# A change to a kernel

A Trainium2 kernel in raw Bass. Each change is traced through the code before it is run; then its result is given, and at the end why.

## The inputs

From the reference program:

~~~python
D_MODEL = 1024
BATCH = 1
SEQ = 1024
DEPTH = 1
DEC_BATCH = 8
DEC_SEQ = 1
PAST_LEN = 2048
PAGE_SIZE = 128
HEAD_DIM = 64
N_HEADS_SB = 8
SB_WIDTH = N_HEADS_SB * HEAD_DIM
SB_BLOCK = 128
SB_BIAS_INIT = -6.0
DIL_CONFIGS = ((128, 1), (512, 4), (2048, 16))
N_DIL_GROUPS = len(DIL_CONFIGS)
HEADS_PER_GROUP = 4
DIL_GROUP_WIDTH = HEADS_PER_GROUP * HEAD_DIM
DIL_WIDTH = N_DIL_GROUPS * DIL_GROUP_WIDTH
IN_SPLITS = (SB_WIDTH,) * 3 + (DIL_WIDTH,) * 3 + (D_MODEL,) * 2
IN_WIDTH = sum(IN_SPLITS)
ROPE_THETA = 10000.0
RMS_EPS = 1e-6
N_EXPERTS = 64
N_EXPERT_GROUPS = 8
TOPK_GROUPS = 4
TOP_K = 8
D_EXPERT = 256
D_SHARED = 256
ROUTED_SCALE = 2.5
MOE_BLOCK_PROMPT = 128
MOE_BLOCK_SAMPLE = 8
kernel_name = 'hybrid_stickbreak_dilated_moe_step'
F32 = jnp.float32
_drawn_inputs = setup_inputs
def setup_inputs(seed: int = 0) -> dict:
    key = jax.random.key(seed)
    ks = iter(jax.random.split(key, 32))
    def nrm(shape, scale=1.0):
        return jax.random.normal(next(ks), shape, jnp.float32) * scale
    def gain(shape):
        return 1.0 + nrm(shape, 0.02)
    n_pages = PAST_LEN // PAGE_SIZE
    n_used = DEC_BATCH * n_pages
    n_pool = n_used + max(1, n_used // 4)
    inp = {}
    inp['x_prompt'] = nrm((BATCH, SEQ, D_MODEL))
    inp['x_sample'] = nrm((DEC_BATCH, DEC_SEQ, D_MODEL))
    inp['cache_sb_kv'] = nrm((DEPTH, n_pool, PAGE_SIZE, 2, N_HEADS_SB, HEAD_DIM))
    inp['page_table'] = jax.random.permutation(next(ks), n_pool)[:n_used].reshape(DEC_BATCH, n_pages).astype(jnp.int32)
    for g, (win, _) in enumerate(DIL_CONFIGS):
        inp['cache_win%d_kv' % g] = nrm((DEPTH, DEC_BATCH, min(win, PAST_LEN), 2, HEADS_PER_GROUP, HEAD_DIM))
    inp['norm1_g'] = gain((DEPTH, D_MODEL))
    inp['w_in'] = nrm((DEPTH, D_MODEL, IN_WIDTH), D_MODEL ** -0.5)
    inp['qn_g'] = gain((DEPTH, HEAD_DIM))
    inp['kn_g'] = gain((DEPTH, HEAD_DIM))
    inp['sb_bias'] = SB_BIAS_INIT + nrm((DEPTH, N_HEADS_SB), 0.1)
    inp['w_br_a'] = nrm((DEPTH, SB_WIDTH, D_MODEL), SB_WIDTH ** -0.5)
    inp['w_br_b'] = nrm((DEPTH, DIL_GROUP_WIDTH, D_MODEL), DIL_GROUP_WIDTH ** -0.5)
    inp['w_out'] = nrm((DEPTH, D_MODEL, D_MODEL), D_MODEL ** -0.5)
    inp['norm2_g'] = gain((DEPTH, D_MODEL))
    inp['w_router'] = nrm((DEPTH, D_MODEL, N_EXPERTS), D_MODEL ** -0.5)
    inp['router_bias'] = nrm((DEPTH, N_EXPERTS), 0.01)
    inp['w_e_gate'] = nrm((DEPTH, N_EXPERTS, D_MODEL, D_EXPERT), D_MODEL ** -0.5)
    inp['w_e_up'] = nrm((DEPTH, N_EXPERTS, D_MODEL, D_EXPERT), D_MODEL ** -0.5)
    inp['w_e_down'] = nrm((DEPTH, N_EXPERTS, D_EXPERT, D_MODEL), D_EXPERT ** -0.5)
    inp['w_s_gate'] = nrm((DEPTH, D_MODEL, D_SHARED), D_MODEL ** -0.5)
    inp['w_s_up'] = nrm((DEPTH, D_MODEL, D_SHARED), D_MODEL ** -0.5)
    inp['w_s_down'] = nrm((DEPTH, D_SHARED, D_MODEL), D_SHARED ** -0.5)
    return inp
def setup_inputs(seed=0):
    import zlib
    import numpy as np
    out = dict(_drawn_inputs(seed))
    spreads = {}
    factors = {'qn_g': 3.554, 'kn_g': 3.178}
    for name, (base, spread) in spreads.items():
        noise = np.random.default_rng([zlib.crc32(name.encode()), seed]).standard_normal(out[name].shape)
        drawn = base * np.exp(spread * noise) if base else spread * noise
        out[name] = __import__('jax').numpy.asarray(drawn.astype(out[name].dtype))
    for name, factor in factors.items():
        out[name] = (out[name] * factor).astype(out[name].dtype)
    return out
~~~

## The kernel

This version passes the check below. Parts that the changes do not touch are left out, as marked.

~~~python
import math
from contextlib import ExitStack
import numpy as np
import concourse.bass as bass
from concourse import mybir
ALU = mybir.AluOpType
ACT = mybir.ActivationFunctionType
F32 = mybir.dt.float32
F32R = mybir.dt.float32r
I32 = mybir.dt.int32
AX_X = mybir.AxisListType.X
P = 128
D = 1024
S = 1024
# ... lines 15 to 29 left out
KC = D // P
# ... lines 31 to 35 left out
DE = 256
BLK = 160
QT = 4
# ... lines 39 to 55 left out
def build(nc, a, o):
# ... lines 57 to 74 left out
    with ExitStack() as ctx:
# ... lines 76 to 81 left out
        ident = sb("ident", [P, P])
        expert_row = sb("expert_row", [1, NBLK + 1], I32)
        slot_info = sb("slot_info", [P, NBLK, 4], I32)
        with ExitStack() as attention:
            turned = attention.enter_context(nc.sbuf_tensor("turned", [P, 20, S], F32))
            phase_project(nc, a, o, scratch, ident, turned)
            branches = ctx.enter_context(ExitStack())
            odT = branches.enter_context(nc.sbuf_tensor("odT", [P, GW // P, T], F32))
            phase_windows(nc, a, o, scratch, ident, turned, odT)
            oT = branches.enter_context(nc.sbuf_tensor("oT", [P, SBH // 2, T], F32))
            phase_stick(nc, a, o, scratch, ident, turned, oT)
# ... lines 93 to 96 left out
            phase_out_route(nc, a, o, scratch, ident, turned, expert_row, slot_info)
        phase_experts(nc, a, o, scratch, ident, expert_row, slot_info)
        phase_finish(nc, a, o, scratch)
def phase_project(nc, a, o, sc, ident, turned):
# ... lines 101 to 118 left out
    with ExitStack() as ctx:
# ... lines 120 to 169 left out
        hT_psum = sem("hT_psum")
# ... lines 171 to 192 left out
        def wait_low(eng, u):
# ... lines 194 to 196 left out
            elif c < POOL_LOW:
# ... lines 198 to 231 left out
        with nc.Block() as block:
            @block.sync
            def _(sp):
# ... lines 235 to 250 left out
                sp.dma_start(ident[:, :], a["ident"]).then_inc(ident_in, 16)
# ... lines 252 to 290 left out
            def _(pool):
# ... lines 292 to 297 left out
                for i in range(NI):
# ... lines 299 to 309 left out
                    pool.tensor_tensor(sqr[:m, :], s_, s_, ALU.mult).then_inc(sqr_ready, 1)
            @block.scalar
            def _(act):
# ... lines 313 to 332 left out
                def take_hT(t):
                    m = rows_of(t)
                    act.wait_ge(hT_psum, t + 1)
# ... lines 336 to 394 left out
            def _(dve):
# ... lines 396 to 400 left out
                def scale_x(t):
# ... lines 402 to 405 left out
                    if t >= 2:
                        dve.wait_ge(hT_psum, t - 1)
                    dve.scalar_tensor_tensor(h[:m, t % 2, :], xin[:m, t % 2, :], r, gain[:m, :], ALU.mult, ALU.mult).then_inc(h_ready, 1)
# ... lines 409 to 413 left out
                def norm(i):
# ... lines 415 to 422 left out
                    chain(dve.tensor_tensor(xh, xh, hrs[:m, :].unsqueeze(2).broadcast_to([m, 8, HD]), ALU.mult))
# ... lines 424 to 427 left out
                    chain(dve.tensor_tensor(xg, xg, gg, ALU.mult))
# ... lines 429 to 433 left out
                    dve.tensor_tensor(ropeA[:m, :].rearrange("p (h d) -> p h d", d=32), x.rearrange("p (h d) -> p h d", d=32), c3, ALU.mult)
                    dve.tensor_tensor(B[:, :, 0, :], x4[:, :, 1, :], s3, ALU.mult)
                    chain(dve.tensor_tensor(B[:, :, 1, :], x4[:, :, 0, :], s3, ALU.mult))
# ... lines 437 to 441 left out
                def score_keys(n):
# ... lines 443 to 448 left out
                    dve.tensor_tensor(prod, kbuf[:, n % NKB], q[:, s % 2, :].unsqueeze(1).broadcast_to([P, GP, SBW]),
                                      ALU.mult).then_inc(s_prod_ready, 1)
# ... lines 451 to 458 left out
                chain(dve.tensor_scalar(qkgain[:, 0, :], qkgain[:, 0, :], HD ** -0.5, None, ALU.mult))
# ... lines 460 to 474 left out
            def _(pe):
                def turn_h(t):
# ... lines 477 to 481 left out
                    for c in range(KC):
                        last = pe.transpose(pH[:, c * P:c * P + m], hv[:, c, :], ident[:m, :m])
                    last.then_inc(hT_psum, 1)
# ... lines 485 to 487 left out
                for i in range(NI + 2):
                    if i < NI:
# ... lines 490 to 495 left out
                        for c in range(KC):
# ... lines 497 to 505 left out
                            elif t == NT - 1:
# ... lines 507 to 510 left out
                    if j >= 0 and items[j]["turned"]:
# ... lines 512 to 517 left out
                        for c in range(4):
                            last = pe.transpose(pT[:, n_turned[j] % 2, c * P:(c + 1) * P],
                                                stage[:, j % NSTAGE, c * P:(c + 1) * P], ident[:, :])
                        last.then_inc(turn_psum, 1)
def phase_stick(nc, a, o, sc, ident, turned, oT):
# ... lines 523 to 526 left out
    for hp in range(SBH // 2):
        for c in range(S // QC):
            top = (c + 1) * QC // P - 1
            for kb in range(top, -1, -1):
                off = max(0, kb * P - c * QC)
                items.append(dict(hp=hp, c=c, kb=kb, off=off, first=kb == top, last=kb == 0, diag=kb * P >= c * QC,
# ... lines 533 to 551 left out
    with ExitStack() as ctx:
# ... lines 553 to 558 left out
        before = sb("before", [P, P])
# ... lines 560 to 621 left out
        with nc.Block() as block:
# ... lines 623 to 639 left out
            def _(dve):
                dve.wait_ge(consts_in, 64)
                dve.tensor_tensor(own_head[:, :], ident[:, 0:HH], ident[:, 32:32 + HH], ALU.add).then_inc(s_mask_ready, 1)
                for b in (2, 3):
                    dve.wait_ge(s_mask_ready, b - 1)
                    dve.tensor_tensor(own_head[:, :], own_head[:, :], ident[:, 32 * b:32 * b + HH], ALU.add).then_inc(s_mask_ready, 1)
                dve.wait_ge(s_mask_ready, 3)
                for i in range(-1, TICKS):
# ... lines 648 to 706 left out
                    if s is not None:
# ... lines 708 to 710 left out
                        dve.tensor_tensor(s_part[:, s % 2, :].rearrange("p (h d) -> p h d", d=HD), s_out.rearrange("p (h d) -> p h d", d=HD),
                                          own_head[:, :].unsqueeze(2).broadcast_to([P, HH, HD]), ALU.mult).then_inc(s_folded, 1)
# ... lines 713 to 715 left out
            def _(pool):
# ... lines 717 to 724 left out
                for i in range(TICKS):
                    if i < NI:
# ... lines 727 to 729 left out
                        if it["diag"]:
                            d = soft[:, i % R, :, off:off + P]
                            pool.tensor_tensor(d, d, before[:, :].unsqueeze(1).broadcast_to([P, 2, P]), ALU.mult).then_inc(soft_masked, 1)
# ... lines 733 to 745 left out
                    if 0 <= j < NI and items[j]["diag"]:
                        pool.wait_ge(prob_ready, j + 1)
                        d = prob[:, j % R, :, items[j]["off"]:items[j]["off"] + P]
                        pool.tensor_tensor(d, d, before[:, :].unsqueeze(1).broadcast_to([P, 2, P]), ALU.mult).then_inc(prob_masked, 1)
# ... lines 750 to 808 left out
            def _(pe):
# ... lines 810 to 812 left out
                for i in range(-1, TICKS):
                    j = i - 3
                    if 0 <= j < NI:
# ... lines 816 to 823 left out
                        if it["first"] and n:
                            pe.wait_ge(out_copied, n)
                        for par in range(2):
                            last = pe.matmul(pO[64 * par:64 * par + 64, off:], v[:, it["kb"], (2 * it["hp"] + par) * HD:(2 * it["hp"] + par + 1) * HD],
                                             prob[:, j % R, par, off:], start=it["first"], stop=it["last"], skip_group_check=True)
# ... lines 829 to 841 left out
                    if 0 <= j < NI:
# ... lines 843 to 849 left out
                        if not it["first"] and prev < QC:
# ... lines 851 to 887 left out
def phase_windows(nc, a, o, sc, ident, turned, odT):
# ... lines 889 to 921 left out
    with ExitStack() as ctx:
# ... lines 923 to 958 left out
        pX = ctx.enter_context(nc.psum_tensor("pX_win", [P, 512], F32))
# ... lines 960 to 1001 left out
        with nc.Block() as block:
# ... lines 1003 to 1048 left out
            def _(pe):
                def sample_values(groups):
                    for g in groups:
                        for h in range(GH):
                            for s in range(NS):
                                dst = pX[:NS, g * GW:(g + 1) * GW] if g < 2 else pO[:NS, (NI - 2) % 2, :GW]
# ... lines 1055 to 1058 left out
                for i in range(-1, STEPS):
# ... lines 1060 to 1071 left out
                    if 0 <= j < NI:
# ... lines 1073 to 1076 left out
                        for h in range(GH):
                            for k in range(nk):
                                last = pe.transpose(pT[:, (h * nk + k) * P:(h * nk + k + 1) * P], e[:, j % ER, h, k * P:(k + 1) * P], ident[:, :])
# ... lines 1080 to 1092 left out
                    if i == ZT - 1:
                        pe.wait_ge(z_ready, NU)
                        pe.transpose(pX[:NR, :P], z[:, :], ident[:, :]).then_inc(zt_psum, 1)
                    if i == ZM:
                        pe.wait_ge(se_ready, 1)
                        pe.transpose(pX[:, :NR], zt[:, :P], ident[:NR, :NR]).then_inc(e_psum, 1)
# ... lines 1099 to 1103 left out
                    for t in tile_at(i, TURN_M):
# ... lines 1105 to 1108 left out
                        for c in range(2):
                            last = pe.transpose(pM[:, c * P:c * P + m], mixed[:m, t % 2, c * P:(c + 1) * P], ident[:m, :m])
# ... lines 1111 to 1143 left out
            def _(dve):
# ... lines 1145 to 1149 left out
                def score(u):
# ... lines 1151 to 1153 left out
                    dve.tensor_tensor(prod[:, u % 2, :], keys[:, s % 2, g * GW:(g + 1) * GW], q[:, s % 2, g * GW:(g + 1) * GW], ALU.mult).then_inc(prod_ready, 1)
# ... lines 1155 to 1158 left out
                for i in range(STEPS):
                    if i < NI:
# ... lines 1161 to 1176 left out
                        dve.tensor_scalar(nmax[:, i % ER, :], packed[:, i % PR, GW:GW + GH], -1.0, None, ALU.mult).then_inc(nmax_ready, 1)
# ... lines 1178 to 1181 left out
                    if i == 0:
                        dve.wait_ge(new_in, 16)
                        chain(dve.tensor_tensor(prodn[:, :], new[:, :DW], new[:, DW:2 * DW], ALU.mult))
# ... lines 1185 to 1187 left out
                    if i == ZT:
                        dve.wait_ge(zt_psum, 1)
                        chain(dve.tensor_copy(zt[:, :P], pX[:NR, :P]))
                        dve.wait_ge(znew_back, 16)
                        chain(dve.tensor_reduce(mde[:, 0:1], zt[:, :], AX_X, ALU.max))
                        dve.tensor_scalar(smax[:, :], mde[:, 0:1], -1.0, None, ALU.mult).then_inc(smax_ready, 1)
# ... lines 1194 to 1196 left out
                    if i == EM:
                        dve.wait_ge(e_psum, 1)
                        dve.wait_ge(em_zero, 1)
                        for s in range(NS):
                            last = dve.tensor_copy(em[:, s, :, s], pX[:, s * 12:(s + 1) * 12])
                        last.then_inc(em_ready, 1)
                    if i == VNEW:
                        dve.wait_ge(mde_back, 16)
                        w3 = mden[:, :, 2:3].broadcast_to([NS, NG * GH, HD])
                        chain(dve.tensor_tensor(vnew[:, :, :].rearrange("p g (h d) -> p (g h) d", d=HD),
                                                new[:, 2 * DW:].rearrange("p (n d) -> p n d", d=HD), w3, ALU.mult))
                    if i == PACK:
                        dve.wait_ge(spv_done, 1)
                        dve.tensor_tensor(s_packed[:, 0:2, :GW], pX[:NS, :].rearrange("p (g n) -> p g n", g=2), vnew[:, 0:2, :], ALU.add)
# ... lines 1211 to 1215 left out
                    for t in tile_at(i, MIX):
# ... lines 1217 to 1219 left out
                        chain(dve.tensor_tensor(wd[:m, :, :], w, comb[:m, t % 2, :, GW + GH:], ALU.mult))
# ... lines 1221 to 1223 left out
                        dve.tensor_tensor(w, w, den[:m, :].unsqueeze(1).broadcast_to([m, NG, GH]), ALU.mult).then_inc(share_ready, 1)
                        if t >= POOL_MIXED:
                            dve.wait_ge(share_ready, t + 1)
                            dve.wait_ge(mixed_ready, t)
                            for g in range(NG):
                                last = dve.tensor_tensor(part[:m, g, :].rearrange("p (h d) -> p h d", d=HD),
                                                         comb[:m, t % 2, g, :GW].rearrange("p (h d) -> p h d", d=HD),
                                                         wg[:m, t % 2, g, :].unsqueeze(2).broadcast_to([m, GH, HD]), ALU.mult)
# ... lines 1232 to 1245 left out
            def _(pool):
# ... lines 1247 to 1256 left out
                def mix(t):
# ... lines 1258 to 1261 left out
                    for g in range(NG):
                        pool.tensor_tensor(part[:m, g, :].rearrange("p (h d) -> p h d", d=HD), comb[:m, t % 2, g, :GW].rearrange("p (h d) -> p h d", d=HD),
                                           wg[:m, t % 2, g, :].unsqueeze(2).broadcast_to([m, GH, HD]), ALU.mult).then_inc(part_step, 1)
# ... lines 1265 to 1283 left out
def phase_gate(nc, a, o, sc, turned, oT, odT):
# ... lines 1285 to 1294 left out
    with ExitStack() as ctx:
# ... lines 1296 to 1322 left out
        with nc.Block() as block:
# ... lines 1324 to 1411 left out
            def _(dve):
# ... lines 1413 to 1425 left out
                for i in range(NI):
# ... lines 1427 to 1435 left out
                    for k in range(2):
                        dve.tensor_tensor(half[:, i % 2, k, :], sig[:, i % 2, k, :], pG[:, i % 2, 2 + k, :NC], ALU.mult).then_inc(half_ready, 1)
# ... lines 1438 to 1443 left out
def phase_out_route(nc, a, o, sc, ident, turned, expert_row, slot_info):
# ... lines 1445 to 1448 left out
    FILL = E * CAP // QT
# ... lines 1450 to 1475 left out
    with ExitStack() as ctx:
# ... lines 1477 to 1496 left out
        before = sb("before_r", [P, P])
        ones = sb("ones_r", [P, P])
        earlier = sb("earlier", [P, EG, EG])
# ... lines 1500 to 1580 left out
        gu_ready = sem("h_gu_ready")
# ... lines 1582 to 1586 left out
        with nc.Block() as block:
            @block.sync
            def _(sp):
# ... lines 1590 to 1601 left out
                sp.dma_start(by_block[:EXTRA, :].rearrange("(n b) x -> b n x", n=QT), fill.unsqueeze(1).broadcast_to([FILL, QT, 2 * BLK])).then_inc(fill_out, 16)
# ... lines 1603 to 1656 left out
            def _(pe):
# ... lines 1658 to 1670 left out
                def turn(u):
# ... lines 1672 to 1675 left out
                    for c in range(KC):
                        last = pe.transpose(pT[:, c * P:c * P + m], h2[:m, u % 2, c * P:(c + 1) * P], ident[:m, :m])
# ... lines 1678 to 1701 left out
                def gate_up(i):
                    n, f = divmod(i, NF)
                    if i == 0:
                        pe.wait_ge(ws_in, 48)
                    if i < 2:
                        pe.wait_ge(x1_ready, NT)
                    else:
                        pe.wait_ge(silu_ready, i - 1)
                    for k in range(2):
                        for c in range(KC):
                            last = pe.matmul(pG[:, i % 2, k, :NC], wgu[:, k, c, f * P:(f + 1) * P], h2T[:, c, n * NC:(n + 1) * NC],
                                             start=(c == 0), stop=(c == KC - 1))
                    last.then_inc(gu_ready, 1)
                for b in range(NT + 3):
# ... lines 1716 to 1723 left out
                    if b >= NT:
                        gate_up(b - NT)
                for i in range(3, NGU - 1):
                    gate_up(i)
                pe.wait_ge(eb_ready, 1)
                pe.matmul(pR[0:1, :NBLK], eb[:NBLK, 1:2], ident[:NBLK, :NBLK], start=True, stop=True).then_inc(eb_psum, 1)
                gate_up(NGU - 1)
                pe.wait_ge(tablef_ready, 1)
                pe.transpose(pT[:, :NBLK], tablef[:, :P], ident[:NBLK, :NBLK])
                pe.transpose(pT[:, P:P + NBLK], tail_rows, ident[:NBLK, :NBLK])
                pe.transpose(pT[:, 2 * P:2 * P + NBLK], slot_weight[:, :P], ident[:NBLK, :NBLK])
                pe.transpose(pT[:, 3 * P:3 * P + NBLK], tail_weight, ident[:NBLK, :NBLK]).then_inc(table_psum, 1)
# ... lines 1736 to 1747 left out
            def _(act):
# ... lines 1749 to 1787 left out
                for i in range(NGU):
                    act.wait_ge(gu_ready, i + 1)
# ... lines 1790 to 1794 left out
            def _(dve):
# ... lines 1796 to 1808 left out
                def choose(t):
# ... lines 1810 to 1820 left out
                    chain(dve.tensor_tensor(eq[:m], eq[:m], earlier[:m], ALU.mult))
                    chain(dve.tensor_tensor(gt[:m], gt[:m], eq[:m], ALU.add))
                    chain(dve.tensor_reduce(rank[:m, :], gt[:m], AX_X, ALU.add))
                    chain(dve.tensor_scalar(gpen[:m, :], rank[:m, :], float(TOPG), -BIG, ALU.is_ge, ALU.mult))
# ... lines 1825 to 1834 left out
                    chain(dve.tensor_tensor(w[:m, t % 2, :], s, mask[:m, t % 2, :], ALU.mult))
                    chain(dve.tensor_reduce(wsum[:m, :], w[:m, t % 2, :], AX_X, ALU.add))
                    chain(dve.reciprocal(wsum[:m, :], wsum[:m, :]))
                    dve.tensor_scalar(w[:m, t % 2, :], w[:m, t % 2, :], wsum[:m, 0:1], 2.5, ALU.mult, ALU.mult).then_inc(weighted, 1)
                    dve.wait_ge(weighted, t + 1)
                def list_pairs(t):
# ... lines 1841 to 1844 left out
                    chain(dve.tensor_tensor(slot[:m, :], slot[:m, :], mask[:m, t % 2, :], ALU.mult))
                    chain(dve.max(d8[:m, :], slot[:m, :]))
                    dve.tensor_scalar(dest[:m, t * TOPK:(t + 1) * TOPK], d8[:m, :], -1.0, None, ALU.add).then_inc(dest_ready, 1)
                    for k in range(TOPK):
                        j = t * TOPK + k
                        last = dve.scalar_tensor_tensor(picked[:m, k, :], slot[:m, :], d8[:m, k:k + 1], w[:m, t % 2, :], ALU.is_equal, ALU.mult,
# ... lines 1851 to 1853 left out
                def count_blocks():
# ... lines 1855 to 1858 left out
                    chain(dve.tensor_tensor_scan(end[:, :], ones[:, :E], nblk[:, :], 0.0, ALU.mult, ALU.add))
                    past, kept, first, row, used = (eb[:, c:c + 1] for c in range(5))
# ... lines 1861 to 1863 left out
                    chain(dve.tensor_tensor(hit[:, :], hit[:, :], end[:, :], ALU.mult))
                    chain(dve.tensor_reduce(first, hit[:, :], AX_X, ALU.max))
                    chain(dve.tensor_scalar(row, past, float(CAP), -float(EXTRA), ALU.mult, ALU.add))
                    chain(dve.tensor_tensor(row, row, number[:, :], ALU.add))
                    chain(dve.tensor_tensor(row, row, first, ALU.subtract))
                    chain(dve.tensor_scalar(used, number[:, :], end[:, E - 1:E], None, ALU.is_lt))
                    chain(dve.tensor_tensor(row, row, used, ALU.mult))
# ... lines 1871 to 1874 left out
                def hidden(i):
                    n, f = divmod(i, NF)
                    dve.wait_ge(silu_ready, i + 1)
                    dve.tensor_tensor(hid[:, f, n * NC:(n + 1) * NC], silu[:, i % 2, :], up[:, i % 2, :], ALU.mult).then_inc(hid_ready, 1)
                chain(dve.memset(one_each, 1.0))
                chain(dve.tensor_tensor_scan(dummy, one_each, one_each, float(T - 1), ALU.mult, ALU.add))
# ... lines 1881 to 1890 left out
                chain(dve.tensor_tensor_scan(base[:, :], ones[:, :E], stride[:, :], float(1 - CAP * BLK), ALU.mult, ALU.add))
# ... lines 1892 to 1894 left out
                for b in range(NT + 4):
# ... lines 1896 to 1901 left out
                    if b < NT:
# ... lines 1903 to 1910 left out
                        dve.scalar_tensor_tensor(h2[:m, b % 2, :].rearrange("p (c q) -> p q c", c=KC), by_chunk(xt), rstd[:m, b:b + 1],
                                                 by_chunk(gain[:m, :]), ALU.mult, ALU.mult).then_inc(h2_ready, 1)
# ... lines 1913 to 1920 left out
                for q in range(QT):
                    dve.tensor_copy(tail_weight[:, q * (BLK - P):(q + 1) * (BLK - P)], slot_weight[:, P:])
                    last = dve.tensor_scalar(tail_rows[:, q * (BLK - P):(q + 1) * (BLK - P)], tablef[:, P:], float(QT), float(q), ALU.mult, ALU.add)
# ... lines 1924 to 1941 left out
def phase_experts(nc, a, o, sc, ident, expert_row, slot_info):
    U = TURN
    NF = DE // P
    TAIL = BLK - P
    QW = D // QT
    JC = KC // QT
    LAG = 2
    FQ = DE // QT
    assert QT * TAIL == P
    h2_quarters = sc["h2"].rearrange("t (q n) -> (t q) n", q=QT)
    x2_quarters = sc["x2"].rearrange("t (q n) -> (t q) n", q=QT)
    w_views = [a[n][0].rearrange("e (p c) f -> e p (c f)", p=P) for n in ("w_e_gate", "w_e_up", "w_e_down")]
    with ExitStack() as ctx:
        sb = lambda name, shape, dt=F32: ctx.enter_context(nc.sbuf_tensor(name, shape, dt))
        sem = sc["semaphore"]
        w = sb("w_e", [P, 2, 3, KC * DE])
        ghi = sb("w_gu_hi", [P, 2, 2, KC, DE], F32R)
        glo = sb("w_gu_lo", [P, 2, 2, KC, DE], F32R)
        whi = sb("w_e_hi", [P, 2, NF * D], F32R)
        wlo = sb("w_e_lo", [P, 2, NF * D], F32R)
        index = sb("index", [P, 2, 2], I32)
        target = sb("target", [P, 2, 4], I32)
        scale = target[:, :, :].bitcast(F32)
        rows = sb("rows", [P, 2, D])
        tail = sb("rows_tail", [P, 2, QW])
        xhi = sb("xT_hi", [P, 2, KC, P], F32R)
        xlo = sb("xT_lo", [P, 2, KC, P], F32R)
        xt = sb("xT_tail", [P, 2, KC, TAIL])
        silu = sb("silu_e", [P, DE])
        hid = sb("hid_e", [P, NF, P])
        silu_q = sb("silu_tail", [P, FQ])
        hid_q = sb("hid_tail_q", [P, FQ])
        hhi = sb("hid_hi", [P, 2, NF, P], F32R)
        hlo = sb("hid_lo", [P, 2, NF, P], F32R)
        hid_t = sb("hid_tail", [P, 2, NF, TAIL])
        y = sb("y_e", [P, D])
        y_tail = sb("y_tail", [P, QW])
        pX = ctx.enter_context(nc.psum_tensor("pX", [P, 2, 512], F32))
        pG = ctx.enter_context(nc.psum_tensor("pG_e", [P, 2, DE], F32))
        pW = ctx.enter_context(nc.psum_tensor("pW_e", [P, 512], F32))
        pH = ctx.enter_context(nc.psum_tensor("pH_e", [P, 512], F32))
        pY = ctx.enter_context(nc.psum_tensor("pY_e", [P, D], F32))
# ... lines 1984 to 1989 stand in the diff
        y_out = sem("e_y_out")
        index_ready = sem("e_index_ready")
        target_ready = sem("e_target_ready")
        x_psum = sem("e_x_psum")
        xhi_ready = sem("e_xhi_ready")
        xlo_ready = sem("e_xlo_ready")
        xt_ready = sem("e_xt_ready")
        ghi_ready = sem("e_ghi_ready")
        glo_ready = sem("e_glo_ready")
        whi_ready = sem("e_whi_ready")
        wlo_ready = sem("e_wlo_ready")
        gu_ready = sem("e_gu_ready")
        gut_ready = sem("e_gut_ready")
        silu_ready = sem("e_silu_ready")
        hid_ready = sem("e_hid_ready")
        hid_q_ready = sem("e_hid_q_ready")
        hT_psum = sem("e_hT_psum")
        hhi_ready = sem("e_hhi_ready")
        silu_q_ready = sem("e_silu_q_ready")
        hlo_ready = sem("e_hlo_ready")
        hid_t_ready = sem("e_hid_t_ready")
        y_ready = sem("e_y_ready")
        y_copied = sem("e_y_copied")
        def seen(it, j, back):
            return not isinstance(it, int) or it * U + j >= back
        with nc.Block() as block:
            def load_last(eng):
                assert T * TOPK > 2 * U * BLK
                return eng.value_load(expert_row[0:1, NBLK:NBLK + 1], min_val=1, max_val=NBLK // U - 2) + 1
            @block.sync
            def _(sp):
                def expert(it, j):
                    return sp.value_load(expert_row[0:1, bass.ds(it * U + j, 1)], min_val=0, max_val=E - 1)
                def load(e, r, k):
                    sp.dma_start(w[:, r, k, :], w_views[k][bass.ds(e, 1)].rearrange("e p n -> (e p) n")).then_inc(w_in[k][r], 16)
                def load_gate_up(it, j):
                    e = expert(it, j)
                    if seen(it, j, 2):
                        sp.wait_ge(gut_ready, it * U + (j - 1))
                        sp.nop(nofuse=True)
                        sp.wait_ge(glo_ready, it * (2 * U) + (2 * j - 2))
                    for k in range(2):
                        load(e, j % 2, k)
                def load_down(it, j):
                    e = expert(it, j)
                    if seen(it, j, 2):
                        sp.wait_ge(y_ready, it * U + (j - 1))
                    load(e, j % 2, 2)
                def body(it):
                    for j in range(U):
                        load_gate_up(it, j)
                        if seen(it, j, 1):
# ... lines 2042 to 2045 left out
                    body(it)
                load_down(last, U - 1)
            @block.gpsimd
            def _(pool):
                def gather(it, j):
                    r = j % 2
                    if seen(it, j, 2):
                        pool.wait_ge(x_psum, it * (3 * U) + 3 * (j - 1))
                    pool.tensor_copy(index[:, r, :], slot_info[:, bass.ds(it * U + j, 1), 0:2]).then_inc(index_ready, 1)
                    pool.wait_ge(index_ready, it * U + (j + 1))
                    pool.nop(nofuse=True)
                    pool.indirect_dma_start(rows[:, r, :], None, sc["h2"], bass.IndirectOffsetOnAxis(ap=index[:, r, 0:1], axis=0)).then_inc(rows_in[r], 16)
                    pool.indirect_dma_start(tail[:, r, :], None, h2_quarters, bass.IndirectOffsetOnAxis(ap=index[:, r, 1:2], axis=0)).then_inc(rows_in[r], 16)
                def aim(it, j):
                    pool.tensor_copy(target[:, j % 2, :], slot_info[:, bass.ds(it * U + j, 1), :]).then_inc(target_ready, 1)
                def scatter(it, j):
                    r = j % 2
                    pool.wait_ge(target_ready, it * U + (j + 1))
                    pool.wait_ge(y_copied, it * (2 * U) + 2 * (j + 1))
                    if seen(it, j, 1):
                        pool.wait_ge(y_out, it * (U * 32) + 32 * j)
                    pool.nop(nofuse=True)
                    pool.indirect_dma_start(sc["x2"], bass.IndirectOffsetOnAxis(ap=target[:, r, 0:1], axis=0), y[:, :], None,
                                            compute_op=ALU.add).then_inc(y_out, 16)
                    pool.indirect_dma_start(x2_quarters, bass.IndirectOffsetOnAxis(ap=target[:, r, 1:2], axis=0), y_tail[:, :], None,
                                            compute_op=ALU.add).then_inc(y_out, 16)
                def body(it, old):
                    for j in range(U):
                        gather(it, j)
                        if old is not None:
                            aim(old, j)
                            scatter(old, j)
                for it in range(LAG):
                    body(it, None)
                last = load_last(pool)
                with pool.Fori(LAG, last + 1) as it:
                    body(it, it - LAG)
                for n in range(LAG):
                    for j in range(U):
                        aim(last - (LAG - 1 - n), j)
                        scatter(last - (LAG - 1 - n), j)
                pool.wait_ge(y_out, last * (U * 32) + U * 32)
# ... lines 2088 to 2113 stand in the diff
                        pe.wait_ge(hid_q_ready, it * U + j)
                    for k in range(2):
                        pe.wait_ge(w_in[k][r], it * (U * 8) + 16 * (j // 2 + 1))
                    for c in range(KC):
                        for q in range(QT):
                            f, h = divmod(q, 2)
                            f0 = c * DE + P * h + f
# ... lines 2121 to 2126 stand in the diff
                        pe.wait_ge(hid_ready, it * U + j)
                    n = 0
                    for c in range(KC):
# ... lines 2130 to 2142 stand in the diff
                    if seen(it, j, 1):
                        pe.wait_ge(hlo_ready, it * U + j)
                        pe.wait_ge(hid_t_ready, it * U + j)
                    for f in range(NF):
                        pe.transpose(hT[:, f, :], hid[:, f, :], ident[:, :])
                    for h in range(2):
                        last = pe.matmul(gT[64 * h:64 * h + 64, :, :], hid_q[:, :], pick[:, h], start=True, stop=True)
                    last.then_inc(hT_psum, 1)
                def down(it, j):
                    r = j % 2
                    pe.wait_ge(hlo_ready, it * U + (j + 1))
                    pe.wait_ge(wlo_ready, it * U + (j + 1))
                    if seen(it, j, 1):
                        pe.wait_ge(y_copied, it * (2 * U) + 2 * j)
                    for h in range(2):
                        n = 0
                        for ht, wt in ((hhi, whi), (hhi, wlo), (hlo, whi)):
                            for f in range(NF):
# ... lines 2161 to 2166 stand in the diff
                            last = pe.matmul(pQ[q * TAIL:(q + 1) * TAIL, :QW], hid_t[:, r, f, :], w[:, r, 2, f * D + q * QW:f * D + (q + 1) * QW],
                                             start=(f == 0), stop=(f == NF - 1))
# ... lines 2169 to 2186 stand in the diff
                    r = j % 2
                    act.wait_ge(w_in[k][r], it * (U * 8) + 16 * (j // 2 + 1))
                    if seen(it, j, 2):
                        act.wait_ge(gu_ready, it * U + (j - 1))
# ... lines 2191 to 2197 stand in the diff
                def w_high(it, j):
                    r = j % 2
                    act.wait_ge(w_in[2][r], it * (U * 8) + 16 * (j // 2 + 1))
                    if seen(it, j, 2):
                        act.wait_ge(y_ready, it * U + (j - 1))
                    act.activation(whi[:, r, :], w[:, r, 2, :], ACT.Copy).then_inc(whi_ready, 1)
                def gate_tail(it, j):
                    act.wait_ge(gut_ready, it * U + (j + 1))
                    if seen(it, j, 1):
                        act.wait_ge(hid_q_ready, it * U + j)
                    act.activation(silu_q[:, :], pW[:, :FQ], ACT.Silu).then_inc(silu_q_ready, 1)
                def gate(it, j):
                    act.wait_ge(gu_ready, it * U + (j + 1))
                    if seen(it, j, 1):
                        act.wait_ge(hid_ready, it * U + j)
                    act.activation(silu[:, :], pG[:, 0, :], ACT.Silu).then_inc(silu_ready, 1)
                def hid_high(it, j):
                    r = j % 2
                    act.wait_ge(hT_psum, it * U + (j + 1))
                    if seen(it, j, 2):
                        act.wait_ge(y_ready, it * U + (j - 1))
                    act.activation(hhi[:, r, :, :], hT, ACT.Copy).then_inc(hhi_ready, 1)
                def put(it, j):
                    act.wait_ge(y_ready, it * U + (j + 1))
                    act.wait_ge(target_ready, it * U + (j + 1))
                    if seen(it, j, 1):
                        act.wait_ge(y_out, it * (U * 32) + 32 * j)
                    act.activation(y[:, :], pY[:, :], ACT.Copy, scale=scale[:, j % 2, 2:3]).then_inc(y_copied, 1)
# ... lines 2226 to 2243 stand in the diff
                    rows_high(0, 0, q)
                body(0, "first")
                last = load_last(act)
                with act.Fori(1, last) as it:
                    body(it, "middle")
                body(last, "last")
                put(last, U - 1)
            @block.vector
            def _(dve):
                def gu_low(it, j, k):
                    r = j % 2
                    dve.wait_ge(ghi_ready, it * (2 * U) + (2 * j + k + 1))
                    if seen(it, j, 2):
                        dve.wait_ge(gu_ready, it * U + (j - 1))
                    dve.tensor_tensor(glo[:, r, k, :, :].rearrange("p c f -> p (c f)"), w[:, r, k, :],
                                      ghi[:, r, k, :, :].rearrange("p c f -> p (c f)").bitcast(F32), ALU.subtract).then_inc(glo_ready, 1)
                def rows_low(it, j, q):
                    r = j % 2
                    dve.wait_ge(xhi_ready, it * (2 * U) + (2 * j + q + 1))
                    if seen(it, j, 2):
                        dve.wait_ge(gu_ready, it * U + (j - 1))
                    dve.tensor_tensor(xlo[:, r, 4 * q:4 * q + 4, :], pX[:, q, :].rearrange("p (c t) -> p c t", t=P),
# ... lines 2266 to 2288 stand in the diff
                    r = j % 2
                    dve.wait_ge(hhi_ready, it * U + (j + 1))
                    if seen(it, j, 2):
                        dve.wait_ge(y_ready, it * U + (j - 1))
                    dve.tensor_tensor(hlo[:, r, :, :], hT, hhi[:, r, :, :].bitcast(F32), ALU.subtract).then_inc(hlo_ready, 1)
# ... lines 2294 to 2314 stand in the diff
                    body(it, "middle")
                body(last, "last")
def phase_finish(nc, a, o, sc):
    sem = sc["semaphore"]
    copied = sem("c_copied")
    with nc.Block() as block:
        @block.sync
        def _(sp):
            sp.dma_start(o[0][0].rearrange("(p n) d -> p (n d)", p=P), sc["x2"][:S, :].rearrange("(p n) d -> p (n d)", p=P)).then_inc(copied, 16)
            sp.dma_start(o[1][:, 0], sc["x2"][S:T, :]).then_inc(copied, 16)
            sp.wait_ge(copied, 32)
_INS = ['x_prompt', 'x_sample', 'cache_sb_kv', 'page_table', 'cache_win0_kv', 'cache_win1_kv', 'cache_win2_kv',
        'norm1_g', 'w_in', 'qn_g', 'kn_g', 'sb_bias', 'w_br_a', 'w_br_b', 'w_out', 'norm2_g', 'w_router', 'router_bias',
        'w_e_gate', 'w_e_up', 'w_e_down', 'w_s_gate', 'w_s_up', 'w_s_down']
_OUTS = ([(1, S, D), (NS, 1, D), (1, 1, S, 2, SBH, HD), (1, NS, 1, 2, SBH, HD)]
         + [s for w in WIN for s in ((1, 1, min(w, S), 2, GH, HD), (1, NS, w, 2, GH, HD))])
def shape_constants():
    c = {}
    i, j = np.arange(P)[:, None], np.arange(P)[None, :]
    c["ident"] = (i == j).astype(np.float32)
    c["ntri"] = -(i >= j).astype(np.float32)
    c["nones"] = -np.ones((P, P), np.float32)
    c["ones"] = np.ones((P, P), np.float32)
    g = np.arange(EG)
    c["earlier"] = np.broadcast_to((g[None, :] < g[:, None]).astype(np.float32), (P, EG, EG)).copy()
    tok = np.arange(NT)[None, :] * P + i
    c["valid"] = (tok < T).astype(np.float32)
    c["tokid"] = tok.astype(np.int32)
    c["turn_first"] = np.broadcast_to(np.arange(0, NBLK, TURN, dtype=np.float32), (P, NBLK // TURN)).copy()
    c["number"] = i.astype(np.float32)
    c["before"] = (i < j).astype(np.float32)
    jj = np.arange(2 * P)[None, :]
    c["band"] = np.where((jj >= i) & (jj <= i + P), 0, -BIG).astype(np.float32)
    share = DIL[2] // (S // P)
    c["pairs"] = np.where((i % share == j % share) & (j <= i), 0, -BIG).astype(np.float32)
    half = HD // 2
    inv = np.float32(10000.0) ** (-np.arange(half, dtype=np.float32) / np.float32(half))
    pos = np.zeros(NT * P, np.float32)
    pos[:S] = np.arange(S)
    pos[S:] = PAST
    ang = pos[:, None] * inv.astype(np.float32)[None, :]
# ... lines 2356 to 2372 left out
~~~

## The check

Each version is built for the chip and then run in the instruction-level simulator with its race detector on. The run must end, and the outputs must be finite and agree with the reference within bounds. A version can fail by a data race, a semaphore race, a deadlock, NaN or inf, wrong values, a read of memory that it has not written, or a refusal by the build. The simulator fills memory that was never written with NaN and refuses most reads of bytes that still belong to an earlier tile.

## Change 1, to the kernel above

~~~diff
--- before.py
+++ after.py
@@ -1984,6 +1984,7 @@
         pQ = ctx.enter_context(nc.psum_tensor("pQ_e", [P, 512], F32))
         hT = pH[:, :NF * P].rearrange("p (f t) -> p f t", f=NF)
         gT = pH[:, NF * P:NF * P + NF * TAIL].rearrange("p (f t) -> p f t", f=NF)
+        xT_turned = pW[:, 2 * FQ:2 * FQ + JC * P].rearrange("p (c n) -> p c n", c=JC)
         pick = ident[:, :].rearrange("p (f h t) -> p h f t", f=NF, h=2)
         w_in = [[sem(f"e_w_in{k}{i}") for i in range(2)] for k in range(3)]
         rows_in = [sem(f"e_rows_in{i}") for i in range(2)]
@@ -2088,26 +2089,26 @@
                 pool.nop(nofuse=True)
             @block.tensor
             def _(pe):
-                def turn_rows(it, j, q):
+                def turn_tail(it, j):
                     r = j % 2
-                    if q == 0:
-                        pe.wait_ge(rows_in[r], it * (U * 16) + 32 * (j // 2 + 1))
-                        if seen(it, j, 1):
-                            pe.wait_ge(xt_ready, it * U + j)
-                    elif q == 1:
-                        if seen(it, j, 1):
-                            pe.wait_ge(xlo_ready, it * (2 * U) + 2 * j)
-                    else:
-                        pe.wait_ge(xlo_ready, it * (2 * U) + (2 * j + 1))
-                    if q < 2:
+                    pe.wait_ge(rows_in[r], it * (U * 16) + 32 * (j // 2 + 1))
+                    if seen(it, j, 1):
+                        pe.wait_ge(xt_ready, it * U + j)
+                    if seen(it, j, 2):
+                        pe.wait_ge(hid_q_ready, it * U + (j - 1))
+                    for c in range(JC):
+                        last = pe.transpose(xT_turned[:, c, :], tail[:, r, c * P:(c + 1) * P], ident[:, :])
+                    last.then_inc(x_psum, 1)
+                def turn_rows(it, j):
+                    r = j % 2
+                    if seen(it, j, 1):
+                        pe.wait_ge(xlo_ready, it * (2 * U) + 2 * j)
+                    for q in range(2):
                         for c in range(4):
                             d0 = (4 * q + c) * P
                             last = pe.transpose(pX[:, q, c * P:(c + 1) * P], rows[:, r, d0:d0 + P], ident[:, :])
-                    else:
-                        for c in range(JC):
-                            last = pe.transpose(pX[:, 0, c * P:(c + 1) * P], tail[:, r, c * P:(c + 1) * P], ident[:, :])
-                    last.then_inc(x_psum, 1)
-                def gate_up(it, j, turn_next):
+                        last.then_inc(x_psum, 1)
+                def gate_up_tail(it, j):
                     r = j % 2
                     pe.wait_ge(xt_ready, it * U + (j + 1))
                     if seen(it, j, 1):
@@ -2121,6 +2122,8 @@
                             last = pe.matmul(pW[q * TAIL:(q + 1) * TAIL, :2 * FQ], xt[:, r, c, :],
                                              w[:, r, 0:2, f0:f0 + P - 1:NF], start=(c == 0), stop=(c == KC - 1))
                     last.then_inc(gut_ready, 1)
+                def gate_up(it, j):
+                    r = j % 2
                     pe.wait_ge(xlo_ready, it * (2 * U) + (2 * j + 2))
                     pe.wait_ge(glo_ready, it * (2 * U) + (2 * j + 2))
                     if seen(it, j, 1):
@@ -2130,13 +2133,7 @@
                         for xs, ws in ((xhi, ghi), (xhi, glo), (xlo, ghi)):
                             last = pe.matmul(pG[:, :, :], xs[:, r, c, :], ws[:, r, :, c, :], start=(n == 0), stop=(n == 3 * KC - 1))
                             n += 1
-                        if c == KC - 1:
-                            last.then_inc(gu_ready, 1)
-                        elif turn_next and c == 1:
-                            turn_rows(it, j + 1, 0)
-                            turn_rows(it, j + 1, 1)
-                        elif turn_next and c == 5:
-                            turn_rows(it, j + 1, 2)
+                    last.then_inc(gu_ready, 1)
                 def turn_hidden(it, j):
                     pe.wait_ge(hid_ready, it * U + (j + 1))
                     pe.wait_ge(hid_q_ready, it * U + (j + 1))
@@ -2161,6 +2158,8 @@
                                 pe.matmul(pY[:, h * 512:(h + 1) * 512], ht[:, r, f, :],
                                           wt[:, r, f * D + h * 512:f * D + (h + 1) * 512], start=(n == 0), stop=(n == 3 * NF - 1))
                                 n += 1
+                def down_tail(it, j):
+                    r = j % 2
                     pe.wait_ge(hid_t_ready, it * U + (j + 1))
                     for f in range(NF):
                         for q in range(QT):
@@ -2169,18 +2168,27 @@
                     last.then_inc(y_ready, 1)
                 def body(it, which):
                     for j in range(U):
-                        gate_up(it, j, which != "last" or j < U - 1)
+                        turn_next = which != "last" or j < U - 1
+                        if turn_next:
+                            turn_tail(it, j + 1)
+                        gate_up_tail(it, j)
+                        if turn_next:
+                            turn_rows(it, j + 1)
+                        gate_up(it, j)
                         if which != "first" or j > 0:
                             down(it, j - 1)
                         turn_hidden(it, j)
-                for q in range(3):
-                    turn_rows(0, 0, q)
+                        if which != "first" or j > 0:
+                            down_tail(it, j - 1)
+                turn_tail(0, 0)
+                turn_rows(0, 0)
                 body(0, "first")
                 last = load_last(pe)
                 with pe.Fori(1, last) as it:
                     body(it, "middle")
                 body(last, "last")
                 down(last, U - 1)
+                down_tail(last, U - 1)
             @block.scalar
             def _(act):
                 def gu_high(it, j, k):
@@ -2191,7 +2199,7 @@
                     act.activation(ghi[:, r, k, :, :].rearrange("p c f -> p (c f)"), w[:, r, k, :], ACT.Copy).then_inc(ghi_ready, 1)
                 def rows_high(it, j, q):
                     r = j % 2
-                    act.wait_ge(x_psum, it * (3 * U) + (3 * j + q + 1))
+                    act.wait_ge(x_psum, it * (3 * U) + (3 * j + q + 2))
                     if seen(it, j, 2):
                         act.wait_ge(gu_ready, it * U + (j - 1))
                     act.activation(xhi[:, r, 4 * q:4 * q + 4, :], pX[:, q, :].rearrange("p (c t) -> p c t", t=P), ACT.Copy).then_inc(xhi_ready, 1)
@@ -2226,18 +2234,18 @@
                     act.activation(y_tail[:, :], pQ[:, :QW], ACT.Copy, scale=scale[:, j % 2, 3:4]).then_inc(y_copied, 1)
                 def body(it, which):
                     for j in range(U):
+                        gate_tail(it, j)
                         if which != "last" or j < U - 1:
                             rows_high(it, j + 1, 0)
                             rows_high(it, j + 1, 1)
                             gu_high(it, j + 1, 0)
-                        gate_tail(it, j)
                         gate(it, j)
                         if which != "last" or j < U - 1:
                             gu_high(it, j + 1, 1)
                         w_high(it, j)
+                        hid_high(it, j)
                         if which != "first" or j > 0:
                             put(it, j - 1)
-                        hid_high(it, j)
                 for k in range(2):
                     gu_high(0, 0, k)
                 for q in range(2):
@@ -2266,23 +2274,26 @@
                                       xhi[:, r, 4 * q:4 * q + 4, :].bitcast(F32), ALU.subtract).then_inc(xlo_ready, 1)
                 def take_tail(it, j):
                     r = j % 2
-                    dve.wait_ge(x_psum, it * (3 * U) + (3 * j + 3))
-                    if seen(it, j, 2):
-                        dve.wait_ge(gut_ready, it * U + (j - 1))
+                    dve.wait_ge(x_psum, it * (3 * U) + (3 * j + 1))
+                    if seen(it, j, 1):
+                        dve.wait_ge(gut_ready, it * U + j)
                     dve.tensor_copy(xt[:, r, :, :].rearrange("p (q c) t -> p q c t", c=JC),
-                                    pX[:, 0, :JC * P].rearrange("p (c q t) -> p q c t", c=JC, q=QT)).then_inc(xt_ready, 1)
+                                    xT_turned.rearrange("p c (q t) -> p q c t", q=QT)).then_inc(xt_ready, 1)
                 def w_low(it, j):
                     r = j % 2
                     dve.wait_ge(whi_ready, it * U + (j + 1))
                     if seen(it, j, 2):
                         dve.wait_ge(y_ready, it * U + (j - 1))
                     dve.tensor_tensor(wlo[:, r, :], w[:, r, 2, :], whi[:, r, :].bitcast(F32), ALU.subtract).then_inc(wlo_ready, 1)
+                def gate_tail(it, j):
+                    if seen(it, j, 1):
+                        dve.wait_ge(hT_psum, it * U + j)
+                    dve.wait_ge(silu_q_ready, it * U + (j + 1))
+                    dve.tensor_tensor(hid_q[:, :], silu_q[:, :], pW[:, FQ:2 * FQ], ALU.mult).then_inc(hid_q_ready, 1)
                 def gate(it, j):
                     if seen(it, j, 1):
                         dve.wait_ge(hT_psum, it * U + j)
                     by_half = lambda ap: ap.rearrange("p (q f) -> p f q", f=NF)
-                    dve.wait_ge(silu_q_ready, it * U + (j + 1))
-                    dve.tensor_tensor(hid_q[:, :], silu_q[:, :], pW[:, FQ:2 * FQ], ALU.mult).then_inc(hid_q_ready, 1)
                     dve.wait_ge(silu_ready, it * U + (j + 1))
                     dve.tensor_tensor(hid[:, :, :], by_half(silu[:, :]), by_half(pG[:, 1, :]), ALU.mult).then_inc(hid_ready, 1)
                 def hid_low(it, j):
@@ -2294,21 +2305,22 @@
                     dve.tensor_copy(hid_t[:, r, :, :], gT).then_inc(hid_t_ready, 1)
                 def body(it, which):
                     for j in range(U):
+                        gate_tail(it, j)
                         if which != "last" or j < U - 1:
+                            take_tail(it, j + 1)
                             rows_low(it, j + 1, 0)
                             rows_low(it, j + 1, 1)
                             gu_low(it, j + 1, 0)
-                            take_tail(it, j + 1)
                         gate(it, j)
                         if which != "last" or j < U - 1:
                             gu_low(it, j + 1, 1)
                         w_low(it, j)
                         hid_low(it, j)
+                take_tail(0, 0)
                 for k in range(2):
                     gu_low(0, 0, k)
                 for q in range(2):
                     rows_low(0, 0, q)
-                take_tail(0, 0)
                 body(0, "first")
                 last = load_last(dve)
                 with dve.Fori(1, last) as it:
~~~

### Trace

1. The diff, hunk by hunk. Let n = it*U + j be the block number.
- Hunk 1: new view `xT_turned = pW[:, 2*FQ : 2*FQ + JC*P]`.
- Hunk 2: PE `turn_rows` is split. `turn_tail` transposes into `xT_turned` and waits on `rows_in`, `xt_ready` and `hid_q_ready`. `turn_rows` writes `pX` and waits on `xlo_ready`. `gate_up_tail` is named.
- Hunk 3: `gate_up` begins after the `gut_ready` increment.
- Hunk 4: the nested `turn_rows` calls leave the `pG` loop.
- Hunk 5: `down_tail` (`pQ`, `y_ready`) is split from `down`.
- Hunk 6: new PE body order, prologue and epilogue.
- Hunk 7: ACT `rows_high` waits for `x_psum` ≥ 3n+q+2.
- Hunk 8: ACT `gate_tail` moves to the front, `hid_high` moves before `put`.
- Hunk 9: DVE `take_tail` reads `xT_turned` and waits for `x_psum` ≥ 3n+1 and `gut_ready` ≥ n. A new DVE `gate_tail` holds the `hid_q` product.
- Hunk 10: new DVE body order and prologue.

2. Shapes and banks. FQ = 256/4 = 64, JC = 8/4 = 2, QW = 256, TAIL = 32. `pW` is [128, 512] fp32, which is 2 KiB per partition. The tail matmuls write columns 0:128 and `xT_turned` is columns 128:384, so it is in bounds and disjoint from them. PSUM holds pX 2 banks, pG 1, pW 1, pH 1, pY 2 and pQ 1, eight as before. The rearrange "p c (q t) -> p q c t" gives [128, 4, 2, 32], the same as the old read. PE writes PSUM and DVE reads one PSUM input, both legal. `xT_turned` is written by `turn_tail(n)` before `take_tail(n)` reads it, through `x_psum`.

3. `x_psum` counts. PE increments once in `turn_tail(n)` (value 3n+1) and twice in `turn_rows(n)` (3n+2, 3n+3). The order is prologue 1, 2, 3, then block 0's body 4, 5, 6. `take_tail` waits for 3n+1 and `rows_high` for 3n+q+2, which match. Pool's `gather` waits for 3(n-1) = 3(n-2)+3, the last increment of block n-2, which covers both `rows` and `tail` of slot r. `turn_rows(n)` has no `rows_in` wait of its own, but PE passed it earlier in `turn_tail(n)`.

4. The shared bank `pW`. The Trainium skill, "PSUM — Partial Sum Buffer", states that two engines on one bank and quadrant at once collide even on disjoint columns, so every pair needs ordering. Five users: T(n) = `turn_tail`, G(n) = `gate_up_tail`, A(n) = ACT `gate_tail`, V(n) = DVE `gate_tail`, K(n) = `take_tail`. PE order is T(0), T(1), G(0), T(2), G(1), and so on.
- T(n+1) waits `xt_ready` ≥ n+1 (K(n) done) and `hid_q_ready` ≥ n (V(n-1) done; V(n-1) waited on `silu_q_ready`, so A(n-1) is done). Its later neighbours A(n), V(n) and K(n+1) wait on `gut_ready` n+1, `silu_q_ready` n+1 and `x_psum` 3n+4.
- G(n) waits `xt_ready` ≥ n+1 and `hid_q_ready` ≥ n. K(n+1) could overlap it, since T(n+1) is already complete, but the new `dve.wait_ge(gut_ready, it * U + j)` with j+1 gives ≥ n+1 and holds it back.
- A(n) against K(n): G(n) waited on K(n), and A(n) waits on G(n).
- A(n) against K(n+1): DVE now runs V(n) before K(n+1), and V(n) holds `dve.wait_ge(silu_q_ready, n+1)`, so K(n+1) issues after A(n) completes.
- V(n) and K(n+1) are two reads on the same engine.
- First trip: T(1) waits `xt_ready` ≥ 1; `seen(0, 1, 2)` is false and no V exists yet. K(0) waits only on `x_psum` ≥ 1, and G(0) waits on it.
No pair on this bank is left unordered.

5. Written-bits in `pW`. G(n) runs c outer and q inner with `start=(c == 0)`, one quadrant per q. No transpose is issued inside the group: T(n+1) comes wholly before it. Does G(n)'s start destroy the turned tail that K(n+1) reads later? The same page states that a first matmul clears the bank's bits but not its data, and unwritten bytes stay readable. Columns 128:384 therefore keep T(n+1)'s result. T(n+2) overwrites them only after `xt_ready` ≥ n+2.

6. `pX`. `turn_rows(n)` waits `xlo_ready` ≥ 2n, meaning both `rows_low(n-1, q)` are done, and each waited on `xhi_ready` for the ACT read. The removed q == 0 wait on `xt_ready` protected the tail in `pX[:, 0]`, which no longer lives there. During block n, ACT reads bank 0 after 3n+2 while PE writes bank 1, a different bank. ACT reads bank 1 while DVE reads bank 0. Each DVE read follows the ACT read of its own bank.

7. SBUF reuse. `xt[r]` written by K(n) was last read by G(n-2); the wait `gut_ready` ≥ n covers it. `hid_q` written by V(n) was last read in `turn_hidden(n-1)`, covered by `hT_psum` ≥ n. `silu_q` written by A(n) waits `hid_q_ready` ≥ n. `xhi`, `ghi`, `glo`, `xlo` keep their `gu_ready` waits, and `gu_ready` still increments once per block.

8. The late `down_tail(n-1)`, now after `turn_hidden(n)`.
- `pQ`: `down(n-1)` earlier on PE waits `y_copied` ≥ 2(n-1), so `put(n-2)` has finished reading `pQ`.
- `hid_t[r]`: its wait is `hid_t_ready` ≥ n. `hid_low(n)` writes the other slot. `hid_low(n+1)` reuses slot r and waits `y_ready` ≥ n.
- `y_ready` rides on the last `pQ` matmul. The Trainium skill, "TensorE: Matmul & The Clock Gate", states that matmuls complete in program order, so the `pY` group is covered too.
- Epilogue: `down(last, U-1)` and `down_tail(last, U-1)` give the final increment for `put(last, U-1)`.
- In the loop, j-1 = -1 gives r = 1, which is the slot of block it*U-1 for even U, as `16 * (j // 2 + 1)` with `U * 8` implies.

9. Deadlock, by trip n.
- PE T(n+1) needs K(n) and V(n-1), both in DVE body n-1, which need only G(n-1), A(n-1), T(n) and `hT_psum` ≥ n-1.
- T(n+1) needs `gather(n+1)`. With LAG = 2, Pool has before it only scatters of blocks up to n-2U, long complete, and `x_psum` ≥ 3n, from body n-1.
- G(n) needs `w_in[0..1]` for n. SP waits `gut_ready` ≥ n-1 and `glo_ready` ≥ 2n-2, both earlier.
- `gu_high(n+1, 0)` in ACT body n needs `load_gate_up(n+1)`. The end of the SP body is left out. From the final `load_down(last, U - 1)`, `load_down(n-1)` stands before it and waits `y_ready` ≥ n-2, from PE body n-2.
- ACT `w_high(n)` needs `load_down(n)`, which waits `y_ready` ≥ n-1, from PE body n-1, and `load_gate_up(n+1)` ahead of it needs `glo_ready` ≥ 2n, from DVE body n-2.
- PE `down(n-1)` needs `hlo`, `wlo` of n-1 (DVE body n-1) and `put(n-2)` (end of ACT body n-1, which needs `y_ready` ≥ n-1, from PE body n-1).
- `put(n-1)` needs `target_ready` ≥ n and `y_out` ≥ 32(n-1). Pool must first pass `gather(n-1+2U)`, which waits `x_psum` ≥ 3(n-2+2U), while PE must have turned block n-3+2U.

10. That last count decides. `aim(old, j)` for block m follows `gather(m+2U)`, which needs `turn_rows(m+2U-2)`. PE turns block k in body k-1, so this is body m+2U-3. PE needs `put(m)` first at `down(m+1)`, in body m+2, after `turn_rows(m+3)`. This holds when 2U-2 ≤ 3, so U ≤ 2. In the passing code `down(m+1)` stood after turns up to m+3 inside `gate_up(m+2)`, the same bound, so the even U is 2. With U = 2, `aim(m)` needs `turn_rows(m+2)` from PE body m+1, which needs only `put(m-1)` later in that body. `put(m)` ends ACT body m+1 and waits on nothing from PE body m+2. `gather(m+5)` follows `scatter(m)` and is needed at T(m+5), later. No cycle forms.

11. Weighing. The counts agree, the waits form no cycle, and the values are unchanged. The riskiest new access is K(n+1) reading `pW` columns 128:384 beside G(n) and A(n). It is closed by `dve.wait_ge(gut_ready, it * U + j)` and by V(n)'s `silu_q_ready` wait standing ahead of it on DVE. The forecast is a pass.

Verdict before the run: it passes the check (chance of passing: 80 in 100).

### Result

The version passed the check. It also gave the right result on a Trainium2 chip.

## Why change 1 passed

A near version failed with a data race:

~~~text
PsumBankConflict: PSUM bank conflict (core 0): DVE READ(pW_e) and the earlier Activation READ(pW_e) both use PSUM bank 3, partitions 0-31, and nothing orders them: the earlier instruction is Activation instruction #863 and engine DVE is only synchronized with Activation instructions through #862.
Prior Instruction I-17669 : ACT Activation wait:S[e_gut_ready]>=1 out=[dt.float32@silu_tail_set:[[64, 128], [1, 64]]] in=[dt.float32@pW_e_set:[[512, 128], [1, 64]], 0, 1, 0] func=ActivationFunctionType.Silu  update:S[e_silu_q_ready]++1
[cut]
~~~

From that version to this one:

~~~diff
--- before.py
+++ after.py
@@ -2235,9 +2235,8 @@
                 def body(it, which):
                     for j in range(U):
+                        gate_tail(it, j)
                         if which != "last" or j < U - 1:
                             rows_high(it, j + 1, 0)
                             rows_high(it, j + 1, 1)
-                        gate_tail(it, j)
-                        if which != "last" or j < U - 1:
                             gu_high(it, j + 1, 0)
                         gate(it, j)
@@ -2307,10 +2306,9 @@
                 def body(it, which):
                     for j in range(U):
+                        gate_tail(it, j)
                         if which != "last" or j < U - 1:
+                            take_tail(it, j + 1)
                             rows_low(it, j + 1, 0)
                             rows_low(it, j + 1, 1)
-                            take_tail(it, j + 1)
-                        gate_tail(it, j)
-                        if which != "last" or j < U - 1:
                             gu_low(it, j + 1, 0)
                         gate(it, j)
~~~

The riskiest access is DVE `take_tail` reading `xT_turned`, columns 128:384 of `pW`, the bank in which ACT `gate_tail` reads `pW[:, :FQ]`. The rule comes from the Trainium skill, "PSUM — Partial Sum Buffer": two engines on one bank and quadrant at once collide, reads against reads and disjoint columns included. The message agrees. Before change 1 the tail was read from `pX`, so this pair did not exist.

`take_tail(it, j + 1)` waits on `x_psum` and `gut_ready`, both PE signals, and `gut_ready` releases ACT `gate_tail(it, j)` at the same value. The order comes from DVE running `gate_tail(it, j)` first, with `dve.wait_ge(silu_q_ready, it * U + (j + 1))`, which the ACT read increments.

The near version ran `take_tail` after `rows_low` and before DVE `gate_tail`, and ACT ran `gate_tail` after both `rows_high`. The last ACT signal that DVE had waited on was then `xhi_ready`, which fits "synchronized with Activation instructions through #862", with the Silu read (I-17669, `e_gut_ready` >= 1, block 0) as #863. The part of the message shown does not name the DVE instruction. It is likely `take_tail(0, 1)`, since the other DVE read of `pW` waits on `silu_q_ready`. A chip run of the near version: not run; by the skill page it could raise `PSUM_COLLISION` and return wrong reads.

The trace in hindsight. The forecast was right. Step 4 decided it: it listed the five users of `pW` and closed A(n) against K(n+1) with V(n)'s `silu_q_ready` wait, likely the pair that failed in the near version.

One false detail, in step 9: "`x_psum` ≥ 3n, from body n-1". The value 3n = 3(n-1)+3 is the last increment of `turn_rows` for block n-1, issued in PE body n-2. The error is on the safe side.

Step 9 inferred the SP order from `load_down(last, U - 1)` because the end of that body is left out. Step 8 inferred an even U and step 10 inferred U = 2, with the value of `TURN` not printed. The finished runs settle that no cycle forms, but do not show the value of U.

To carry over. When a change moves a PSUM result into spare columns of a bank already in use, list every engine that touches the bank and find an ordering for each pair, ACT read against DVE read included. A wait on the PE's semaphore that releases both readers does not order them against each other.
